# Hybrid transformer forward pass with recurrent and attention mixers and feed-forward layers

A Trainium2 kernel in Tile, and a series of changes to it. Each change is traced through the code, then its result is given.

Activations are kept as eight 128-row tiles `xr[i]`, with a feature-major copy held as high and low float32r halves in `Feat`; `mm3` multiplies each split pair with three matmuls accumulated in PSUM. Weights come from HBM through `raw`, are split by ScalarE and VectorE, and feed TensorE, while VectorE and ScalarE evacuate the `a` and `b` PSUM tiles. `pipe` issues the stages of a row tile at fixed lags, and generators such as `qk`, `first4` and `front` spread projection work between attention steps or start a feed-forward early. `run_ffn` walks groups of feed-forward slices: `front` makes the hidden slice, and `down_tile` with `add` accumulates the previous group into `xr`. Semaphores follow from the traced reads and writes of each tile, and a tag's slots are handed out in the order of first writes.

## The inputs

The reference program's inputs, by name, type and shape:

~~~text
x: float32 [1, 1024, 1024]
even_w_in: float32 [1, 1024, 2048]
even_b_in: float32 [1, 2048]
even_conv_w: float32 [1, 31, 512]
even_conv_b: float32 [1, 512]
even_cnorm_g: float32 [1, 512]
even_cnorm_b: float32 [1, 512]
even_lru_conv_w: float32 [1, 4, 512]
even_lru_conv_b: float32 [1, 512]
even_w_a: float32 [1, 8, 64, 64]
even_b_a: float32 [1, 512]
even_w_x: float32 [1, 8, 64, 64]
even_b_x: float32 [1, 512]
even_lru_lambda: float32 [1, 512]
even_w_out: float32 [1, 1024, 1024]
odd_w_qkv: float32 [1, 1024, 3072]
odd_lambda_q1: float32 [1, 64]
odd_lambda_k1: float32 [1, 64]
odd_lambda_q2: float32 [1, 64]
odd_lambda_k2: float32 [1, 64]
odd_subln_g: float32 [1, 128]
odd_w_out: float32 [1, 1024, 1024]
mix_ln_g: float32 [2, 1024]
mix_ln_b: float32 [2, 1024]
ffn_w_gate: float32 [2, 1024, 2816]
ffn_w_up: float32 [2, 1024, 2816]
ffn_w_down: float32 [2, 2816, 1024]
ffn_ln_g: float32 [2, 1024]
ffn_ln_b: float32 [2, 1024]
c_2: float32 [1, 1024]
w_ada_2: float32 [1, 1024, 6144]
b_ada_2: float32 [1, 6144]
w_in_2: float32 [1, 1024, 2064]
b_gate_2: float32 [1, 16]
mlstm_norm_w_2: float32 [1, 512]
w_out_2: float32 [1, 1024, 1024]
ln1_g_2: float32 [1, 1024]
ln1_b_2: float32 [1, 1024]
w_ff1_2: float32 [1, 1024, 4096]
b_ff1_2: float32 [1, 4096]
w_ff2_2: float32 [1, 4096, 1024]
b_ff2_2: float32 [1, 1024]
ln2_g_2: float32 [1, 1024]
ln2_b_2: float32 [1, 1024]
~~~

## The kernel

This version passes the check below. Parts that the changes do not touch are left out, as marked.

~~~python
import math
from contextlib import ExitStack
import numpy as np
import concourse.bass as bass
import concourse.tile as tile
from concourse import mybir
from concourse.masks import make_identity
F32 = mybir.dt.float32
F32R = mybir.dt.float32r
BF16 = mybir.dt.bfloat16
AF = mybir.ActivationFunctionType
ALU = mybir.AluOpType
AX = mybir.AxisListType
P = 128
S = 1024
D = 1024
KT = D // P
NTT = S // P
H512 = 512
EPS = 1e-5
DN_ALPHA = 4.0 ** 0.25
ALPHA2 = 2.0 ** 0.25
LAMBDA_INIT = 0.8 - 0.6 * math.exp(-0.3)
NF1 = 2816 // P
NF2 = 4096 // P
NEG = -1.0e30
LATE = 0
L2 = 2
DV = 1
LEAD = 2
FA, FB, FC = (4, 4, 3, 3, 3, 3, 2, 2), (3, 3, 3, 3, 2, 2, 1, 0), (3, 3, 2, 2, 2, 2, 1, 1)
ND2 = (2,) * 8
TS, TS0, TSM, T2 = True, False, True, 3
SE, SO, S2, S3, S4 = 1, 0, 1, 0, 1
NMV, N2 = 0, 1
LE, LO = 2, 2
LV, LF, TV, TF = 6, 4, 5, 3
COLS = {}
_n = 0
for _name, _w in (
    ("b_in", 16), ("conv_w", 124), ("conv_b", 4), ("cnorm_g", 4), ("cnorm_b", 4),
    ("lconv_w", 16), ("lconv_b", 4), ("b_a", 4), ("b_x", 4), ("lam", 4),
    ("subln_g", 1), ("b_ff1", 32), ("norm_w", 4), ("lqk", 4),
    ("c", 8), ("b_ada", 16), ("mix_g0", 8), ("mix_b0", 8), ("ffn_g0", 8), ("ffn_b0", 8), ("mix_g1", 8),
    ("mix_b1", 8),
):
    COLS[_name] = _n
    _n += _w
NCOL = _n
ROWS = ["mix_g0", "mix_b0", "ffn_g0", "ffn_b0", "mix_g1", "mix_b1", "ffn_g1", "ffn_b1",
        "ln1_g", "ln1_b", "ln2_g", "ln2_b", "b_ff2", "b_gate"] + [f"ada{m}" for m in range(6)]
def half(h):
    return slice(h * H512, (h + 1) * H512)
def blk(i):
    return slice(i * P, (i + 1) * P)
class Feat:
    def __init__(self, net):
        self.net, self.halves = net, [None, None]
    def __getitem__(self, h):
        if self.halves[h] is None:
            self.halves[h] = self.net.x16("xh"), self.net.x16("xl")
        return self.halves[h]
    def rows(self, k, i):
        hi, lo = self[i // 4]
        return hi[:, k, blk(i % 4)], lo[:, k, blk(i % 4)]
class Net:
    def __init__(self, ctx, tc, A):
# ... lines 68 to 70 left out
        pool = lambda name, bufs, **k: ctx.enter_context(tc.tile_pool(name=name, bufs=bufs, **k))
# ... lines 72 to 81 left out
        self.ident = self.cst.tile([P, P], F32, name="ident")
        make_identity(nc, self.ident)
        self.col = self.cst.tile([P, NCOL], F32, name="col")
        nc.sync.dma_start(self.col, A["cols"])
        self.ones = self.cst.tile([P, P], F32, name="ones")
        nc.gpsimd.memset(self.ones, 1.0)
        self.mhalf = self.cst.tile([P, 8], F32, name="mhalf")
        nc.gpsimd.memset(self.mhalf, -0.5)
    def name(self, s):
        self.n += 1
        return f"{s}_{self.n}"
    def c(self, name, i=0):
        k = COLS[name] + i
        return self.col[:, k:k + 1]
    def u(self, name, shape=(P, D), dt=F32):
        return self.up.tile(list(shape), dt, tag="u", name=self.name(name))
    def x16(self, name, shape=(P, KT, H512), dt=F32R):
        return self.xp.tile(list(shape), dt, tag="x", name=self.name(name))
    def small(self, name, w):
        return self.mp.tile([P, w], F32, tag=f"s{w}", name=self.name(name), bufs=16 if w <= 2 else (6 if w <= 8 else (2 if w > 16 else 1)))
    def tmp(self, name, bufs=3):
        return self.mp.tile([P, H512], F32, tag="t512", name=self.name(name), bufs=bufs)
    def pa(self, name):
        return self.psa.tile([P, H512], F32, tag="a", name=self.name(name))
    def pb(self, name):
        return self.psb.tile([P, D], F32, tag="b", name=self.name(name))
    def split(self, hi, lo, src):
        self.nc.scalar.copy(hi, src)
        self.nc.vector.tensor_sub(lo, src, hi.bitcast(F32))
    def raw(self, src, shape=(P, D)):
        r = self.rp.tile(list(shape), F32, tag="raw", name=self.name("raw"))
        self.nc.sync.dma_start(r, src)
        return r
    def wpair(self, r, shape=(P, D), pool=False):
        if pool:
            hi, lo = self.u("wh", shape, F32R), self.u("wl", shape, F32R)
        else:
            hi = self.wp.tile(list(shape), F32R, tag="w", name=self.name("wh"))
            lo = self.wp.tile(list(shape), F32R, tag="w", name=self.name("wl"))
        self.split(hi, lo, r)
        return hi, lo
    def weight(self, src, shape=(P, KT, P), pool=False):
        return self.wpair(self.raw(src, shape), shape, pool)
    def mm3(self, out, l, r, first, last):
        mm = self.nc.tensor.matmul
        mm(out, l[0], r[0], start=first, stop=False)
        mm(out, l[0], r[1], start=False, stop=False)
        mm(out, l[1], r[0], start=False, stop=last)
    def feat_steps(self, out, w, x, h):
        for k in range(KT):
            self.mm3(out, (w[0][:, k, :], w[1][:, k, :]),
                     (x[h][0][:, k, :], x[h][1][:, k, :]), k == 0, k == KT - 1)
            if k % 2:
                yield
    def feat(self, out, w, x, h):
        for _ in self.feat_steps(out, w, x, h):
            pass
    def gb(self, g, b):
        t = []
        for n in (g, b):
            r = ROWS.index(n)
            t.append(self.u("gb"))
            self.nc.sync.dma_start(t[-1], self.A["rows"][r:r + 1, :].to_broadcast([P, D]))
        return t
    def rsqrt(self, out, var, scale, eps):
        nc = self.nc
        nc.gpsimd.tensor_scalar(out, var, scale, eps, op0=ALU.mult, op1=ALU.add)
        nc.gpsimd.tensor_tensor(out, out, self.mhalf[:, :out.shape[-1]], op=ALU.pow)
    def stats(self, t, n):
        nc = self.nc
        parts = (n + H512 - 1) // H512
        st = self.mp.tile([P, parts, 6], F32, tag=f"bn{parts}", name=self.name("st"), bufs=6)
        for j in range(parts):
            nc.vector.bn_stats(st[:, j, :], t[:, j * H512:min(n, (j + 1) * H512)])
        mv = self.small("mv", 2)
        nc.vector.bn_aggr(mv, st)
        rs = self.small("rs", 1)
        self.rsqrt(rs, mv[:, 1:2], 1.0, EPS)
        return mv, rs
    def sum_of(self, t):
        a = self.sums[id(t)] = self.small("sum", 1)
        return a
    def ln_stats(self, t):
        a = self.sums.pop(id(t), None)
        if a is None:
            mv, rs = self.stats(t, D)
            self.moments[id(t)] = mv[:, 0:1], rs, 1.0
            return
        nc = self.nc
        nm, sq, rs = self.small("nm", 1), self.small("sq", 1), self.small("rs", 1)
        (nc.vector if NMV else nc.gpsimd).tensor_scalar(nm, a, -1.0 / D, None, op0=ALU.mult)
        junk = self.mp.tile([P, D], BF16, tag="t512", name=self.name("junk"), bufs=3)
        nc.scalar.activation(junk, t, AF.Square, bias=nm, accum_out=sq)
        self.rsqrt(rs, sq, 1.0 / D, EPS)
        self.moments[id(t)] = nm, rs, -1.0
    def ln_apply(self, t, gb=None, eng=None, out=None, acc=False, on_dve=False):
        nc = self.nc
        o = t if out is None else out
        mu, rs, sign = self.moments.pop(id(t))
        if gb is not None and eng is None:
            nc.vector.scalar_tensor_tensor(o, t, mu, gb[0], op0=ALU.subtract if sign > 0 else ALU.add, op1=ALU.mult)
            nc.vector.scalar_tensor_tensor(o, o, rs, gb[1], op0=ALU.mult, op1=ALU.add,
# ... lines 184 to 186 left out
        else:
# ... lines 188 to 190 left out
            if gb is not None:
                eng[0].tensor_mul(o, o, gb[0])
                eng[1].tensor_add(o, o, gb[1])
    def pipe(self, stages, tiles=range(NTT)):
        n = len(tiles)
        for t in range(n + max(lag for lag, _ in stages)):
            for lag, f in stages:
                if 0 <= t - lag < n:
                    f(tiles[t - lag])
# ... lines 200 to 222 left out
    def cols(self, name, n=KT):
        k = COLS[name]
        return self.col[:, k:k + n]
    def load_w_out(self, src, k0):
        w = self.x16("woh", (P, 4, D)), self.x16("wol", (P, 4, D))
        for k in range(4):
            r = self.raw(src[:, k0 + k, :])
            self.split(w[0][:, k, :], w[1][:, k, :], r)
        return w
    def y_tile(self):
        y = self.u("y", (P, 2, 4, P), F32R)
        return y[:, 0], y[:, 1]
    def rows_half(self, p, y, w, h, first=True):
        for k in range(4):
            self.mm3(p, (y[0][:, k, :], y[1][:, k, :]),
                     (w[0][:, k, half(h)], w[1][:, k, half(h)]), first and k == 0, k == 3)
    def rows_out(self, y, w):
        p = self.pb("yo")
        for h in range(2):
            self.rows_half(p[:, half(h)], y, w, h)
        return p
    def softplus_small(self, out, y, w, z):
        nc = self.nc
        nc.vector.tensor_scalar_add(z, y, 2.0)
        nc.vector.reciprocal(z, z)
        nc.vector.tensor_mul(z, z, y)
        nc.vector.tensor_mul(w, z, z)
        nc.vector.tensor_scalar_mul(out, w, 1.0 / 17.0)
        for d in (15, 13, 11, 9, 7, 5, 3):
            nc.vector.scalar_tensor_tensor(out, out, 1.0 / d, w, op0=ALU.add, op1=ALU.mult)
        nc.vector.scalar_tensor_tensor(out, out, 1.0, z, op0=ALU.add, op1=ALU.mult)
        nc.vector.tensor_scalar_mul(out, out, 2.0)
    def mixer_even(self, xr, xn, start):
# ... lines 256 to 277 left out
        ca = self.cst.tile([P, 8], F32, name="ca")
        nc.vector.tensor_scalar_mul(ca[:, 0:4], sp, 8.0)
        nc.vector.tensor_scalar_mul(ca[:, 4:8], sp, -8.0)
        def proj(t, evac):
            w = self.weight(A["w_in0"][t])
            for h in range(2):
                p = self.pa("pi")
                self.feat(p, w, x, h)
                evac(p, h)
        ga = [self.u("ga") for _ in range(4)]
# ... lines 288 to 291 left out
        def a_proj(c):
            g = ga[c]
            def gate(p, h):
                nc.scalar.activation(g[:, half(h)], p, AF.Sigmoid, bias=self.c("b_in", 4 + c))
            def val(p, h):
                nc.vector.scalar_tensor_tensor(g[:, half(h)], p, self.c("b_in", c), g[:, half(h)],
                                               op0=ALU.add, op1=ALU.mult)
# ... lines 299 to 302 left out
            for h in range(2):
                for w, evac in zip(w0, (gate, val)):
                    p = self.pa("pi")
                    self.feat(p, w, x, h)
                    evac(p, h)
        def conv(c, h):
            lo_, hi_ = h * H512, (h + 1) * H512
            nc.vector.tensor_scalar(co[c][:, lo_:hi_], ga[c][:, lo_:hi_], self.c("conv_w", 31 * c + 30),
                                    self.c("conv_b", c), op0=ALU.mult, op1=ALU.add)
            for s in range(1, 31):
                a = max(lo_, s)
                nc.vector.scalar_tensor_tensor(
                    co[c][:, a:hi_], ga[c][:, a - s:hi_ - s], self.c("conv_w", 31 * c + 30 - s),
                    co[c][:, a:hi_], op0=ALU.mult, op1=ALU.add)
        def r_proj(c):
            rec = recs[c] = self.u("rec")
            def evr(p, h):
                nc.scalar.activation(rec[:, half(h)], p, AF.Identity, bias=self.c("b_in", 12 + c))
            proj(12 + c, evr)
        def lru(c):
# ... lines 323 to 329 left out
            for h in range(2):
                for j, (dst, b) in enumerate(((r, "b_a"), (ig, "b_x"))):
                    p = self.pb("pg")[:, 0:H512]
                    nc.tensor.matmul(p, wg[:, 4 * j + c, :], rc[:, half(h)], start=True, stop=True)
                    nc.scalar.activation(dst[:, half(h)], p, AF.Sigmoid, bias=self.c(b, c))
            nc.scalar.activation(a, r, AF.Exp, scale=ca[:, 4 + c:5 + c])
            nc.scalar.activation(r, r, AF.Tanh, scale=ca[:, c:c + 1])
            nc.gpsimd.tensor_mul(ig, ig, rc)
            nc.scalar.activation(rc, a, AF.Square)
# ... lines 339 to 343 left out
        def g_proj(c):
            g = self.u("gel")
            def evg(p, h):
                nc.scalar.activation(g[:, half(h)], p, AF.Gelu_apprx_tanh, bias=self.c("b_in", 8 + c))
            proj(8 + c, evg)
            rec = recs[c]
            nc.gpsimd.tensor_mul(g, g, rec)
            hi, lo = self.u("ybh", dt=F32R), self.u("ybl", dt=F32R)
            nc.scalar.copy(hi, g)
            nc.vector.tensor_sub(lo, g, hi.bitcast(F32))
            yb.append((hi, lo))
# ... lines 355 to 364 left out
        wb, wa = (self.load_w_out(A["w_out0"], k) for k in (4, 0))
        for i in range(NTT):
            xr.append(self.u("xr"))
            nc.sync.dma_start(xr[i], A["x"][blk(i), :])
        def rows_b(p, i, last):
            for h in range(2):
                for c in range(4):
                    self.mm3(p[:, half(h)], (yb[c][0][:, blk(i)], yb[c][1][:, blk(i)]),
                             (wb[0][:, c, half(h)], wb[1][:, c, half(h)]), c == 0, last and c == 3)
        def prod_b(i):
            p = self.pb("yo")
            rows_b(p, i, True)
            nc.vector.scalar_tensor_tensor(xr[i], xr[i], DN_ALPHA, p, op0=ALU.mult, op1=ALU.add)
        ys, st = {}, {}
        norm, feat = self.mixer_end(xr, xn, "mix_g0", "mix_b0")
        def prep0(i):
            p = self.pa("pt")
            for c in range(4):
                nc.tensor.transpose(p[:, blk(c)], co[c][:, blk(i)], self.ident)
            mv, rs = self.stats(p, H512)
            t = st[i] = self.tmp("t")
            nc.vector.tensor_scalar(t, p, mv[:, 0:1], rs, op0=ALU.subtract, op1=ALU.mult)
        def prep1(i):
            p, t = self.pa("pt"), st[i]
            for c in range(4):
                nc.tensor.transpose(p[:, blk(c)], t[:, blk(c)], self.ident)
            t = self.tmp("t")
            for c in range(4):
                nc.scalar.activation(t[:, blk(c)], p[:, blk(c)], AF.Silu, scale=self.c("cnorm_g", c),
                                     bias=self.c("cnorm_b", c))
            ys[i] = self.y_tile()
            self.split(*ys[i], t.rearrange("p (c t) -> p c t", c=4))
        def prod_ab(i):
            p, y = self.pb("yo"), ys.pop(i)
            rows_b(p, i, False)
            for h in range(2):
                self.rows_half(p[:, half(h)], y, wa, h, False)
            nc.vector.scalar_tensor_tensor(xr[i], xr[i], DN_ALPHA, p, op0=ALU.mult, op1=ALU.add,
                                           accum_out=self.sum_of(xr[i]) if SE else None)
        def prod_a(i):
            p = self.rows_out(ys.pop(i), wa)
            nc.vector.scalar_tensor_tensor(xr[i], xr[i], 1.0, p, op0=ALU.mult, op1=ALU.add,
                                           accum_out=self.sum_of(xr[i]) if SE else None)
        for c in range(2):
            conv(c, 1)
        pre = [(0, prep0), (1, prep1)]
        self.pipe(pre + [(2, prod_ab), (2, lambda i: prod_b(i + 4)), (3, norm)], range(4))
        for c in range(2, 4):
            conv(c, 1)
        def more(i):
            if i == NTT - 1:
                for _ in range(3):
                    start()
        self.pipe(pre + [(0, lambda i: feat(i - 4)), (LE, prod_a), (LE, more), (LE + 1, norm), (LE + 2, feat)],
                  range(4, 8))
    def mixer_end(self, xr, xn, g, b):
        def norm(i):
            self.ln_stats(xr[i])
            self.ln_apply(xr[i])
        def feat(i):
            self.to_feat(xr[i], i, xn, self.cols(g), self.cols(b), small=TSM)
        return norm, feat
    def affine(self, xr, g, b):
        gb = self.gb(g, b)
        for t in xr:
            self.nc.vector.tensor_mul(t, t, gb[0])
            self.nc.vector.tensor_add(t, t, gb[1])
    def down_tile(self, i, hs, ws):
        p = self.pb("dn")
        for j, (hh, hl) in enumerate(hs):
            for h in range(2):
                self.mm3(p[:, half(h)], (hh[:, blk(i)], hl[:, blk(i)]),
                         (ws[j][0][:, half(h)], ws[j][1][:, half(h)]),
                         j == 0, j == len(hs) - 1)
        return p
    def until(self, gen):
        for r in gen:
            if r is not None:
                return r
    def run_ffn(self, nf, front, down_weight, add, stages, tail, side=None, begin=None, ahead=(), late=LATE):
        if tail == 3:
            groups = [[0]] + [[f, f + 1] for f in range(1, nf - 3, 2)] + [[nf - 3, nf - 2, nf - 1]]
        else:
            groups = [[f, f + 1] for f in range(0, nf, 2)]
        begun = {}
        calls = iter(ahead)
        def start():
            f = next(calls)
            begun.setdefault(f, front(f))
            next(begun[f])
        yield start
        ready, rest = None, []
        for grp in groups:
            hs = []
            for n, f in enumerate(grp):
                gen = begun.get(f) or front(f)
                hs.append(self.until(gen))
                if grp is not groups[-1] or n < len(grp) - late:
                    self.until(gen)
                else:
                    rest.append(gen)
                if f == 0 and begin is not None:
                    begin()
                if side is not None:
                    for _ in range(3):
                        next(side, None)
                if n == 0 and ready is not None:
                    for i in range(NTT):
                        add(i, self.down_tile(i, *ready), False)
                    ready = None
            ready = (hs, [down_weight(f) for f in grp])
        if side is not None:
            for _ in side:
                pass
        def down(i):
            if i == 4:
                for gen in rest:
                    self.until(gen)
            add(i, self.down_tile(i, *ready), True)
        self.pipe(stages + [(0, down)])
        yield
    def ffn(self, x, xr, layer, stages, tail, side=None):
        nc, A = self.nc, self.A
        wgu, wdn = A[f"w_gu{layer}"], A[f"w_dn{layer}"]
        done = [False] * NTT
        def front(f):
            wg = self.weight(wgu[f, :, 0])
            wu = self.weight(wgu[f, :, 1])
            hh, hl = self.u("hh", dt=F32R), self.u("hl", dt=F32R)
            for h in range(2):
                pg = self.pa("pg")
                self.feat(pg, wg, x, h)
                yield
                pu = self.pa("pu")
                self.feat(pu, wu, x, h)
                t = self.tmp("t")
                nc.scalar.activation(t, pg, AF.Silu)
                nc.vector.tensor_mul(t, t, pu)
                self.split(hh[:, half(h)], hl[:, half(h)], t)
                yield hh, hl
        def add(i, p, last):
            nc.vector.scalar_tensor_tensor(xr[i], xr[i], 1.0 if done[i] else DN_ALPHA, p, op0=ALU.mult, op1=ALU.add,
                                           accum_out=self.sum_of(xr[i]) if last else None)
            done[i] = True
        return self.run_ffn(NF1, front, lambda f: self.weight(wdn[f], (P, D), True), add, stages, tail, side,
                            lambda: self.affine(xr, f"mix_g{layer}", f"mix_b{layer}"), (0, 0, 1))
    def tail(self, xr, g, b, after):
        st = {}
        x = Feat(self)
        def norm(i):
            self.ln_stats(xr[i])
            self.ln_apply(xr[i])
        def feat(i):
            if i == 0:
                st["gb"] = self.gb(g, b)
            self.to_feat(xr[i], i, x, self.cols(g), self.cols(b), small=TS0)
            self.nc.vector.tensor_mul(xr[i], xr[i], st["gb"][0])
            self.nc.vector.tensor_add(xr[i], xr[i], st["gb"][1])
        return [(TV, lambda i: after(i, x)), (TF, feat), (1, norm)], x
    def odd_start(self):
        nc, A = self.nc, self.A
        self.spill = self.dram.tile([S, D], F32, name="spill")
        c0 = COLS["lqk"]
        pr = self.small("pr", 2)
        nc.vector.tensor_mul(pr, self.col[:, c0:c0 + 2], self.col[:, c0 + 2:c0 + 4])
        pl = self.pa("pl")
        nc.tensor.matmul(pl[:, 0:2], self.ones, pr, start=True, stop=True)
        ex = self.small("ex", 2)
        es = self.small("es", 2)
# ... lines 534 to 537 left out
        self.nlam = self.cst.tile([P, 1], F32, name="nlam")
        nc.vector.tensor_sub(self.nlam, ex[:, 1:2], ex[:, 0:1])
        nc.vector.tensor_scalar_add(self.nlam, self.nlam, -LAMBDA_INIT)
    def v_weights(self, pair):
        return [self.weight(self.A["w_v"][pair, :, 4 * j:4 * j + 4, :], (P, 4, 2 * P)) for j in range(2)]
    def v_tile(self, x, w, v, i):
        p = self.pa("pv")
        for k in range(KT):
            self.mm3(p[:, :256], x.rows(k, i),
                     (w[k // 4][0][:, k % 4, :], w[k // 4][1][:, k % 4, :]), k == 0, k == KT - 1)
            if k % 4 == 3:
                yield
        self.nc.scalar.copy(v[i // 4][:, i % 4, :], p[:, :256])
    def odd_after(self, xr):
        st = {}
        def after(i, x):
            if i == 0:
                self.odd_start()
                st["w"] = self.v_weights(0)
                st["v"] = self.v0 = [self.u("v", (P, 4, 2 * P)) for _ in range(2)]
            self.nc.sync.dma_start(self.spill[blk(i), :], xr[i])
            for _ in self.v_tile(x, st["w"], st["v"], i):
                pass
        return after
    def mixer_odd(self, x, xr, xn, start):
        nc, A = self.nc, self.A
        spill, nlam = self.spill, self.nlam
        od = self.dram.tile([S, D], F32, name="od")
        cos, sin = self.u("cos"), self.u("sin")
        nc.sync.dma_start(cos, A["rope"][0])
        nc.sync.dma_start(sin, A["rope"][1])
        qkt, vt, ohs = {}, {0: self.v0}, {}
        def qk(hd):
            sq = [self.u("sq", dt=F32R) for _ in range(2)]
            hh = [self.u("kh", dt=F32R) for _ in range(2)]
            kl = self.u("kl", dt=F32R)
            qkt[hd] = sq, hh, kl
            ws = {}
            order = [(w, h) for w in range(2) for h in range(2)]
            if hd == 7:
                order.sort(key=lambda e: e[1])
            for which, h in order:
                if which not in ws:
                    ws[which] = self.weight(A["w_qk"][2 * hd + which])
                w = ws[which]
                p = self.pa("pq")
                yield from self.feat_steps(p, w, x, h)
                cs = half(h)
                t1, t2 = self.tmp("t1"), self.tmp("t2")
                for m in range(4):
                    o = 32 * (m ^ 1)
                    nc.scalar.copy(t2[o:o + 32, :], p[32 * m:32 * m + 32, :])
                nc.vector.tensor_mul(t1, p, cos[:, cs])
                nc.vector.tensor_mul(t2, t2, sin[:, cs])
                nc.vector.tensor_add(t1, t1, t2)
                for m in range(2):
                    a, b = slice(64 * m, 64 * m + 64), slice(64 * (1 - m), 64 * (1 - m) + 64)
                    if which == 0:
                        nc.scalar.copy(sq[m][a, cs], t1[a, :])
                        nc.vector.tensor_sub(sq[m][b, cs], t1[a, :], sq[m][a, cs].bitcast(F32))
                    else:
                        nc.scalar.copy(hh[m][a, cs], t1[a, :])
                        nc.scalar.copy(hh[m][b, cs], t1[a, :])
                        nc.vector.tensor_sub(kl[a, cs], t1[a, :], hh[m][a, cs].bitcast(F32))
                if hd == 7 and (which, h) == (1, 0):
                    out["w0"] = self.load_w_out(A["w_out1"], 0)
        def vals(pair, part):
            if part == 0:
                vals.w = self.v_weights(pair)
                vt[pair] = [self.u("v", (P, 4, 2 * P)) for _ in range(2)]
            for i in range(4 * part, 4 * part + 4):
                yield from self.v_tile(x, vals.w, vt[pair], i)
        stage = {}
        def scores(hd, i):
            sq, hh, kl = qkt[hd]
            n = P * (i + 1)
            pm, l = [], self.small("l", 2)
            for m in range(2):
                a = slice(64 * m, 64 * m + 64)
                p = self.pb("sc")
                for s in range(0, n, H512):
                    e = min(n, s + H512)
                    nc.tensor.matmul(p[:, s:e], sq[m][:, blk(i)], hh[m][:, s:e], start=True, stop=False)
                    nc.tensor.matmul(p[:, s:e], sq[m][a, blk(i)], kl[a, s:e], start=False, stop=True)
                nc.vector.memset(p[0:64, n - 64:n], NEG)
                mx = self.small("mx", 1)
                nc.vector.reduce_max(mx, p[:, :n], axis=AX.X)
                nc.vector.tensor_scalar_mul(mx, mx, -0.125)
                e_ = self.u("e")
                nc.scalar.activation(e_[:, :n], p[:, :n], AF.Exp, bias=mx, scale=0.125,
                                     accum_out=l[:, m:m + 1])
                pm.append(e_)
            r = self.small("r", 2)
            nc.vector.reciprocal(r, l)
            cf = self.small("cf", 1)
            nc.vector.scalar_tensor_tensor(cf, l[:, 0:1], nlam, r[:, 1:2], op0=ALU.mult, op1=ALU.mult)
            nc.vector.scalar_tensor_tensor(pm[0][:, :n], pm[1][:, :n], cf, pm[0][:, :n],
                                           op0=ALU.mult, op1=ALU.add)
            stage[hd, i] = pm[0], r
        def trans(hd, i):
            pm, r = stage[hd, i]
            ats = []
            for j in range(0, i + 1, 4):
                je = min(i + 1, j + 4)
                pt = self.pa("pt")
                for b in range(j, je):
                    nc.tensor.transpose(pt[:, blk(b - j)], pm[:, blk(b)], self.ident)
                at = self.tmp("at")
                nc.scalar.copy(at[:, :(je - j) * P], pt[:, :(je - j) * P])
                ats.append(at)
            stage[hd, i] = ats, r
        def pv(hd, i):
# ... lines 650 to 652 left out
            if i == 0:
                ohs[hd] = self.u("oh", (P, NTT, P))
            oh = ohs[hd]
            po = self.pa("po")
# ... lines 657 to 660 left out
            ss = self.small("ss", 1)
            nc.scalar.activation(sq_, po[:, 0:P], AF.Square, scale=r[:, 0:1], accum_out=ss)
            rs = self.small("rs", 1)
            self.rsqrt(rs, ss, 1.0 / P, EPS)
            nc.vector.tensor_scalar(rs, rs, r[:, 0:1], 1.0 - LAMBDA_INIT, op0=ALU.mult, op1=ALU.mult)
            nc.vector.tensor_scalar_mul(oh[:, i, :], po[:, 0:P], rs)
            if i == NTT - 1 and hd < 7:
                nc.sync.dma_start(od[:, hd * P:(hd + 1) * P].rearrange("(i p) d -> p i d", p=P), oh)
        out = {}
        otile = {}
        def heads4(i, h0):
            o = self.u("o", (P, H512))
            n = 4 if h0 == 0 else 3
            nc.sync.dma_start(o[:, 0:n * P], od[blk(i), h0 * P:(h0 + n) * P])
            pt = self.pa("pt")
            for k in range(4):
                nc.tensor.transpose(pt[:, blk(k)], o[:, blk(k)] if k < n else ohs[7][:, i, :], self.ident)
            yh, yl = otile[i] = self.y_tile()
            p3 = pt.rearrange("p (k t) -> p k t", k=4)
            nc.scalar.mul(yh, p3, self.c("subln_g"))
            nc.vector.scalar_tensor_tensor(yl, p3, self.c("subln_g"), yh.bitcast(F32),
                                           op0=ALU.mult, op1=ALU.subtract)
        def first4():
            w = out["w0"]
            heads4(0, 0)
            for i in range(NTT):
                y = otile.pop(i)
                xr.append(self.u("xr"))
                nc.sync.dma_start(xr[i], spill[blk(i), :])
                for h in range(2):
                    p = self.pa("pw")
                    self.rows_half(p, y, w, h)
                    nc.vector.scalar_tensor_tensor(xr[i][:, half(h)], xr[i][:, half(h)], DN_ALPHA, p,
                                                   op0=ALU.mult, op1=ALU.add)
                    if h == 0 and i < NTT - 1:
                        heads4(i + 1, 0)
                    yield
            out["w"] = self.load_w_out(A["w_out1"], 4)
        def o_prod(i):
            p = self.rows_out(otile.pop(i), out["w"])
            nc.vector.scalar_tensor_tensor(xr[i], xr[i], 1.0, p, op0=ALU.mult, op1=ALU.add,
                                           accum_out=self.sum_of(xr[i]) if SO else None)
        for _ in qk(0):
            pass
        steps = [(hd, i) for hd in range(8) for i in range(NTT)]
        shares = [FA] * 6 + [FB, FC]
        for n in range(LEAD):
            scores(*steps[n])
        last = first4()
        fill = iter(())
        for n, (hd, i) in enumerate(steps):
            if i == 0:
                if hd < 7:
                    for _ in fill:
                        pass
                def filler(hd=hd):
                    if hd < 7:
                        yield from qk(hd + 1)
                    if hd < 6:
                        yield from vals(hd // 2 + 1, hd % 2)
                    else:
                        for _ in last:
                            yield
                fill = filler()
                left = list(shares[hd])
            if n + LEAD < len(steps):
                if steps[n + LEAD][1] == 0:
                    assert sum(left[:i]) >= 16
                scores(*steps[n + LEAD])
            k = left[i]
            for _ in range((k + 1) // 2):
                next(fill, None)
            trans(hd, i)
            for _ in range(k // 2):
                next(fill, None)
            pv(hd, i)
        for _ in last:
            pass
        norm, feat = self.mixer_end(xr, xn, "mix_g1", "mix_b1")
        def more(i):
            if i == NTT - 1:
                for _ in range(3):
                    start()
        self.pipe([(0, lambda i: heads4(i, 4)), (LO + 2, feat), (LO + 1, norm), (LO, o_prod), (LO, more)])
    def ada(self):
        nc, A = self.nc, self.A
        self.mod = self.cst.tile([P, 16], F32, name="mod")
        self.modd = self.dram.tile([6, D], F32, name="modd")
        ca = self.cst.tile([P, KT], F32, name="cact")
        c0 = COLS["c"]
        nc.scalar.activation(ca, self.col[:, c0:c0 + KT], AF.Silu)
        for m in range(6):
            acc = self.u("acc")
            for k in range(KT):
                yield
                r = self.raw(A["w_ada"][m, :, k, :])
                if k == 0:
                    nc.vector.tensor_scalar_mul(acc, r, ca[:, 0:1])
                else:
                    nc.vector.scalar_tensor_tensor(acc, r, ca[:, k:k + 1], acc, op0=ALU.mult, op1=ALU.add)
            yield
            add = 1.0 if m in (1, 2, 4, 5) else 0.0
            if m < 2:
                p = self.pa("pm")
                for j in range(KT):
                    nc.tensor.matmul(p[:, j:j + 1], acc[:, blk(j)], self.ones[:, 0:1], start=True, stop=True)
                b0 = COLS["b_ada"] + 8 * m
                nc.vector.scalar_tensor_tensor(self.mod[:, 8 * m:8 * m + 8], p[:, 0:8], add,
                                               self.col[:, b0:b0 + 8], op0=ALU.add, op1=ALU.add)
            else:
                p = self.pb("pm")
                for h in range(2):
                    nc.tensor.matmul(p[:, half(h)], self.ones, acc[:, half(h)], start=True, stop=True)
                r = self.rp.tile([P, D], F32, tag="raw", name=self.name("raw"))
                k = ROWS.index(f"ada{m}")
                nc.sync.dma_start(r[0:1, :], A["rows"][k:k + 1, :])
                nc.vector.scalar_tensor_tensor(r[0:1, :], p[0:1, :], add, r[0:1, :], op0=ALU.add, op1=ALU.add)
                nc.sync.dma_start(self.modd[m:m + 1, :], r[0:1, :])
    def mod_row(self, m):
        r = self.u("mrow")
        self.nc.sync.dma_start(r, self.modd[m:m + 1, :].to_broadcast([P, D]))
        return r
    def b2_tail(self, xr):
        nc, A = self.nc, self.A
        self.spill2 = self.dram.tile([S, D], F32, name="spill2")
        st, x = {}, Feat(self)
        def norm1(i):
            if i == 0:
                st["gb"] = self.gb("ffn_g1", "ffn_b1")
            self.ln_apply(xr[i], st["gb"], acc=True)
            nc.sync.dma_start(self.spill2[blk(i), :], xr[i])
        def norm2(i):
            self.ln_apply(xr[i], on_dve=N2)
        def feat(i):
            if i == 0:
                st["w"] = self.v2_weights(0)
                self.v1 = []
            self.to_feat(xr[i], i, x, self.mod[:, 8:16], self.mod[:, 0:8], ND2[i], TS)
        def vals(i):
            self.v2_tile(x, st["w"], i, 0)
        stats = lambda i: self.ln_stats(xr[i])
        return [(1, stats), (L2, stats), (LV, vals), (LF, feat), (1, norm1), (L2, norm2)], x
    def v2_weights(self, q):
        return [self.weight(self.A["w_v2"][q, :, 4 * j:4 * j + 4, :], (P, 4, 2 * P)) for j in range(2)]
    def v2_tile(self, x, w, i, q):
# ... lines 806 to 810 left out
        while h < 2:
            n = 4 * i + 2 * q + h
            run = min(2 - h, 7 - n % 7)
            if n // 7 == len(self.v1):
                t = self.u("v1", (P, 7, P + 1))
                self.nc.gpsimd.memset(t[:, :, P:P + 1], 1.0)
                self.v1.append(t)
            self.nc.scalar.copy(self.v1[n // 7][:, n % 7:n % 7 + run, 0:P],
                                p[:, h * P:(h + run) * P].rearrange("p (h d) -> p h d", d=P))
            h += run
    def block2_mix(self, x):
        nc, A = self.nc, self.A
        spill, v1 = self.spill2, self.v1
        ogd = self.dram.tile([4, P, S], F32, name="ogd")
        zd = self.dram.tile([4, P, S], F32, name="zd")
        yfd = self.dram.tile([4, P, S], F32, name="yfd")
        def vv(j, h):
            n = 4 * j + h
            return v1[n // 7][:, n % 7, :]
        gr = self.u("gr")
        w = self.weight(A["w_g2"], (P, KT, 40))
        for h in range(2):
            p = self.pa("pg")
            for k in range(KT):
                self.mm3(p[0:40, :], (w[0][:, k, :], w[1][:, k, :]),
                         (x[h][0][:, k, :], x[h][1][:, k, :]), k == 0, k == KT - 1)
            nc.scalar.copy(gr[0:40, half(h)], p[0:40, :])
        wv = self.v2_weights(1)
        self.v2_tile(x, wv, 0, 1)
        gt_ = self.u("gt", (P, 8, P))
        f3 = lambda t: t.rearrange("p (t g) -> p t g", g=8)
        n64 = iter(range(14))
        def s64():
            k = next(n64)
            return gt_[:, k // 2, 64 * (k % 2):64 * (k % 2) + 64]
        g0 = self.small("g0", 16)
        r13 = ROWS.index("b_gate")
        nc.sync.dma_start(g0, A["rows"][r13:r13 + 1, 0:16].to_broadcast([P, 16]))
        pt = self.pa("pt")
        for i in range(NTT):
            nc.tensor.transpose(pt[:, 40 * i:40 * i + 40], gr[0:40, blk(i)], self.ident[0:40, 0:40])
        p3 = pt[:, 0:320].rearrange("p (t g) -> p t g", g=40)
# ... lines 853 to 866 left out
        RI, RF = self.u("RI"), self.u("RF")
        for src, dst in ((gf, RF), (gi, RI)):
# ... lines 869 to 874 left out
            for c in range(8):
                nc.tensor.matmul(p[0:8, blk(c)], f3(zf)[:, c, :], self.ident, start=True, stop=False)
                nc.tensor.matmul(p[0:8, blk(c)], f3(zb)[:, 7 - c, :], jrev, start=False, stop=True)
            nc.scalar.copy(dst[0:8, :], p[0:8, :])
        ch = lambda t: t[0:8, :].rearrange("p (c t) -> p c t", t=P)
        mk = self.u("mk")
        nc.gpsimd.memset(mk[0:8, :], 1.0)
        nc.gpsimd.memset(ch(mk)[:, :, 0:1], 0.0)
        B, M = self.u("B"), self.u("M")
        ST = self.u("ST")
# ... lines 885 to 912 left out
        TM = [self.u("TM", (P, 8, P)) for _ in range(2)]
        sm, sw = self.u("sm", (P, 8, P), F32R), self.u("sw", (P, 4, P), F32R)
        cm = self.u("cm")
        def proj_steps(t, evac):
            w = self.weight(A["w_in2"][t])
            for h in range(2):
                p = self.pa("pi")
                self.feat(p, w, x, h)
                evac(p, h)
                yield
        def proj(t, evac):
            for _ in proj_steps(t, evac):
                pass
        kq = [self.u("kq") for _ in range(4)]
        kT, qT = kq[:2], kq[2:]
        def kq_proj(t):
            proj(t, lambda p, h: nc.scalar.mul(kq[t][:, half(h)], p, 0.125 if t >= 2 else 1.0))
# ... lines 930 to 945 left out
        CC, SS = cm[:, 256:384], cm[:, 384:512]
# ... lines 947 to 978 left out
        C = [self.u("C", (P, 7, P + 1)) for _ in range(4)]
# ... lines 980 to 1003 left out
                def evz(p, h):
                    z = self.tmp("z")
                    nc.scalar.activation(z, p, AF.Identity, accum_out=zs[:, 2 * g + h:2 * g + h + 1])
                    nc.sync.dma_start(zd[g, :, half(h)], z)
                yield from proj_steps(4 + g, evz)
            for g in range(4):
                def evo(p, h):
                    t = self.tmp("og")
                    nc.scalar.activation(t, p, AF.Sigmoid)
                    nc.sync.dma_start(ogd[g, :, half(h)], t)
# ... lines 1014 to 1024 left out
        H = {}
# ... lines 1026 to 1141 left out
        def gather(i):
# ... lines 1143 to 1150 left out
            for h in range(4):
                st = self.mp.tile([P, 6], F32, tag="bn4", name=self.name("st"), bufs=4)
# ... lines 1153 to 1183 left out
        def norm1(i):
            self.ln_apply(xr[i], gb, acc=S3)
        def norm2(i):
            t = self.u("h2")
            self.ln_apply(xr[i], rows, (nc.gpsimd, nc.gpsimd), t)
            h2.append(t)
# ... lines 1190 to 1192 left out
    def block2_ff(self, xr, h2, out):
# ... lines 1194 to 1204 left out
        def front(f):
            w1 = self.weight(A["w_f1"][f])
            hh, hl = self.u("hh", dt=F32R), self.u("hl", dt=F32R)
            for h in range(2):
                p = self.pa("pf")
                self.feat(p, w1, x, h)
                t = self.tmp("t")
                nc.scalar.activation(t, p, AF.Relu, bias=self.c("b_ff1", f))
                nc.vector.tensor_mul(t, t, t)
                self.split(hh[:, half(h)], hl[:, half(h)], t)
                yield hh, hl
        def down_weight(f):
            r = self.raw(A["w_f2"][f])
            nc.gpsimd.tensor_mul(r, r, g2)
            return self.wpair(r, pool=True)
        def add(i, p, last):
            nc.vector.scalar_tensor_tensor(xr[i], xr[i], 1.0 if cnt[i] else ALPHA2, p, op0=ALU.mult, op1=ALU.add,
                                           accum_out=self.sum_of(xr[i]) if last and S4 else None)
            if cnt[i] == 2:
                nc.gpsimd.tensor_add(xr[i], xr[i], b2)
            cnt[i] += 1
        def norm(i):
            if i == 0:
                st["gb"] = self.gb("ln2_g", "ln2_b")
            self.ln_apply(xr[i], st["gb"])
            nc.sync.dma_start(out[blk(i), :], xr[i])
# ... lines 1231 to 1240 left out
    def tiles(w, n):
        k, m = w.shape
        return f(w.reshape(k // P, P, m // n, n).transpose(2, 1, 0, 3))
    def kmaj(w):
        return f(w.reshape(w.shape[0] // P, P, w.shape[1]).transpose(1, 0, 2))
# ... lines 1246 to 1267 left out
    def put(name, a):
        a = a.reshape(P, -1) if a.ndim == 2 else a.reshape(-1, P).T
        col[:, COLS[name]:COLS[name] + a.shape[1]] = a
# ... lines 1271 to 1354 left out
def kernel(**inputs):
# ... lines 1356 to 1359 left out
    A = {}
    for n, a in arrays.items():
        A[n] = nc.dram_tensor(n, a.shape, mybir.dt.from_np(a.dtype), kind="ExternalInput").ap()
    out = nc.dram_tensor("y", (S, D), F32, kind="ExternalOutput").ap()
# ... lines 1364 to 1368 left out
~~~

## The check

Each version is built for the chip and then run in the instruction-level simulator with its race detector on. The run must end, and the outputs must be finite and agree with the reference within bounds. A version can fail by a data race (a PSUM bank conflict among them), a semaphore race, a deadlock, NaN or inf, wrong values, a read of memory that it has not written, or a refusal by the build. The simulator fills memory that was never written with NaN and refuses most reads of bytes that still belong to an earlier tile. Tile gives a tile its slot at its first write; tiles of one tag take their slots in the order in which the code first writes them, while other ready work may be reordered; a deadlock over slots is found when the kernel is built.

## Change 1, to the kernel above

~~~diff
--- before.py
+++ after.py
@@ -28,10 +28,13 @@
 L2 = 2
 DV = 1
 LEAD = 2
-FA, FB, FC = (4, 4, 3, 3, 3, 3, 2, 2), (3, 3, 3, 3, 2, 2, 1, 0), (3, 3, 2, 2, 2, 2, 1, 1)
+FA, FB, FC = (4, 4, 3, 3, 3, 3, 2, 2), (4, 4, 4, 4, 1, 2, 2, 2), (2, 2, 2, 2, 1, 1, 1, 1)
 ND2 = (2,) * 8
 TS, TS0, TSM, T2 = True, False, True, 3
 SE, SO, S2, S3, S4 = 1, 0, 1, 0, 1
+NC1 = 0
+AF0, AS = 8, (0, 0, 0)
+ME, MO = (0, 1, 2), (1, 0, 2)
 NMV, N2 = 0, 1
 LE, LO = 2, 2
 LV, LF, TV, TF = 6, 4, 5, 3
@@ -405,18 +408,15 @@
             p = self.rows_out(ys.pop(i), wa)
             nc.vector.scalar_tensor_tensor(xr[i], xr[i], 1.0, p, op0=ALU.mult, op1=ALU.add,
                                            accum_out=self.sum_of(xr[i]) if SE else None)
-        for c in range(2):
+        for c in range(NC1):
             conv(c, 1)
         pre = [(0, prep0), (1, prep1)]
         self.pipe(pre + [(2, prod_ab), (2, lambda i: prod_b(i + 4)), (3, norm)], range(4))
-        for c in range(2, 4):
+        for c in range(NC1, 4):
             conv(c, 1)
-        def more(i):
-            if i == NTT - 1:
-                for _ in range(3):
-                    start()
-        self.pipe(pre + [(0, lambda i: feat(i - 4)), (LE, prod_a), (LE, more), (LE + 1, norm), (LE + 2, feat)],
-                  range(4, 8))
+        more = lambda i: start() if i == NTT - 1 else None
+        self.pipe(pre + [(0, lambda i: feat(i - 4)), (LE, prod_a), (LE + ME[0], more), (LE + ME[1], more),
+                         (LE + ME[2], more), (LE + 1, norm), (LE + 2, feat)], range(4, 8))
     def mixer_end(self, xr, xn, g, b):
         def norm(i):
             self.ln_stats(xr[i])
@@ -429,6 +429,7 @@
         for t in xr:
             self.nc.vector.tensor_mul(t, t, gb[0])
             self.nc.vector.tensor_add(t, t, gb[1])
+            yield
     def down_tile(self, i, hs, ws):
         p = self.pb("dn")
         for j, (hh, hl) in enumerate(hs):
@@ -447,11 +448,13 @@
         else:
             groups = [[f, f + 1] for f in range(0, nf, 2)]
         begun = {}
-        calls = iter(ahead)
+        calls, shares = iter(ahead), iter(AS)
         def start():
             f = next(calls)
             begun.setdefault(f, front(f))
             next(begun[f])
+            for _ in range(next(shares)):
+                next(begin, None)
         yield start
         ready, rest = None, []
         for grp in groups:
@@ -464,7 +467,11 @@
                 else:
                     rest.append(gen)
                 if f == 0 and begin is not None:
-                    begin()
+                    for _ in range(AF0):
+                        next(begin, None)
+                if f == 1 and begin is not None:
+                    for _ in begin:
+                        pass
                 if side is not None:
                     for _ in range(3):
                         next(side, None)
@@ -507,7 +514,7 @@
                                            accum_out=self.sum_of(xr[i]) if last else None)
             done[i] = True
         return self.run_ffn(NF1, front, lambda f: self.weight(wdn[f], (P, D), True), add, stages, tail, side,
-                            lambda: self.affine(xr, f"mix_g{layer}", f"mix_b{layer}"), (0, 0, 1))
+                            self.affine(xr, f"mix_g{layer}", f"mix_b{layer}"), (0, 0, 1))
     def tail(self, xr, g, b, after):
         st = {}
         x = Feat(self)
@@ -580,14 +587,15 @@
                 if which not in ws:
                     ws[which] = self.weight(A["w_qk"][2 * hd + which])
                 w = ws[which]
+                scale = 1.0 if which else 0.125
                 p = self.pa("pq")
                 yield from self.feat_steps(p, w, x, h)
                 cs = half(h)
                 t1, t2 = self.tmp("t1"), self.tmp("t2")
                 for m in range(4):
                     o = 32 * (m ^ 1)
-                    nc.scalar.copy(t2[o:o + 32, :], p[32 * m:32 * m + 32, :])
-                nc.vector.tensor_mul(t1, p, cos[:, cs])
+                    nc.scalar.mul(t2[o:o + 32, :], p[32 * m:32 * m + 32, :], scale)
+                nc.vector.scalar_tensor_tensor(t1, p, scale, cos[:, cs], op0=ALU.mult, op1=ALU.mult)
                 nc.vector.tensor_mul(t2, t2, sin[:, cs])
                 nc.vector.tensor_add(t1, t1, t2)
                 for m in range(2):
~~~

The change redistributes FB and FC, issues all second-half conv calls after the first pipe, spreads the even mixer's start calls, makes affine a generator stepped by run_ffn, and multiplies the q projection by 0.125 in qk. Two things are to be checked: whether affine has covered every tile of xr before the first add, and whether the logits reaching Exp in scores carry the 0.125 exactly once.

`affine` yields after each tile, `xr` has 8 tiles and `AF0` is 8, so `for _ in range(AF0):` at `f == 0` issues all 8 multiply and add pairs. The first group is `[0]` or `[0, 1]`, and `ready` is `None` throughout it. `add` is first called in the second group, after `affine` has run dry. Every tile is covered before its first `add`.

For `which == 0`, `scale` is 0.125 in both `nc.scalar.mul(t2[o:o + 32, :], p[32 * m:32 * m + 32, :], scale)` and the product with `cos[:, cs]`, so `sq` holds 0.125 q; k keeps 1.0. The PSUM tile `p` in `scores` is therefore already 0.125 q·k.

`scores` still computes `nc.vector.tensor_scalar_mul(mx, mx, -0.125)` and passes `scale=0.125` to `AF.Exp`. The Trainium skill's page "ScalarE: Activation LUTs" gives an activation as func(scale * in + bias), so q·k enters with 0.125 * 0.125 = 1/64 instead of 1/8. Bias and input agree, so the exponents stay finite and at most zero, but all eight heads get a flattened softmax and wrong attention weights.

Verdict: it gives wrong values.

Result: the version gave wrong values.

~~~text
output 0 (1, 1024, 1024): relative error 7.904e-01 (under 2e-2 is asked for); farthest at (0, 39, 899): 7.124253749847412 for -8.381922721862793
~~~

## Change 2, to the kernel above

~~~diff
--- before.py
+++ after.py
@@ -28,7 +28,7 @@
 L2 = 2
 DV = 1
 LEAD = 2
-FA, FB, FC = (4, 4, 3, 3, 3, 3, 2, 2), (3, 3, 3, 3, 2, 2, 1, 0), (3, 3, 2, 2, 2, 2, 1, 1)
+FA, FB, FC = (4, 4, 3, 3, 3, 3, 2, 2), (4, 4, 4, 4, 1, 2, 2, 2), (2, 2, 2, 2, 1, 1, 1, 1)
 ND2 = (2,) * 8
 TS, TS0, TSM, T2 = True, False, True, 3
 SE, SO, S2, S3, S4 = 1, 0, 1, 0, 1
~~~

The change redistributes the filler steps of heads 6 and 7 in FB and FC, so that more of them fall in head 6 and fewer in head 7. Two things are to be checked: whether the qk(7) steps that scores(7, 0) reads are issued before it, and whether the u slots suffice for the xr, o and y tiles that first4 writes earlier, beside those still live.

`feat_steps` yields 4 times and `qk(7)` runs it 4 times, so the 17th `next(fill, None)` of head 6 finishes the last rotation. `scores(7, 0)` is issued at step (6, 6), after 4+4+4+4+1+2 = 19 such calls, which also satisfies `assert sum(left[:i]) >= 16`. All of `qkt[7]` is written before that read, and `out["w0"]`, set on the 9th call, precedes `first4`, which begins on the 17th.

`first4` begins at (6, 4), just after the last reads of `cos` and `sin`. When `scores(6, 7)` writes, the live `u` tiles are 5 of `qk(6)`, 5 of `qk(7)`, 2 `v`, 1 `oh`, 4 `e`, 1 `xr` and 2 `y`: 20. In head 7, `scores(7, 5)` comes after 13 steps of `first4`: 5 + 2 + 1 + 4 plus 7 `xr` and 2 `y` make 21. `scores(7, 6)` has 8 `xr` and 1 `y`, again 21.

The version it starts from holds the same 21 at `scores(7, 7)`, also after 13 steps, so slot demand does not rise. Each `o` ends with its own transposes.

Verdict: it passes the check.

Result: the version passed the check.

## Change 3, on top of change 2

~~~diff
--- before.py
+++ after.py
@@ -32,6 +32,9 @@
 ND2 = (2,) * 8
 TS, TS0, TSM, T2 = True, False, True, 3
 SE, SO, S2, S3, S4 = 1, 0, 1, 0, 1
+NC1 = 0
+AF0, AS = 8, (0, 0, 0)
+ME, MO = (0, 1, 2), (1, 0, 2)
 NMV, N2 = 0, 1
 LE, LO = 2, 2
 LV, LF, TV, TF = 6, 4, 5, 3
@@ -405,18 +408,15 @@
             p = self.rows_out(ys.pop(i), wa)
             nc.vector.scalar_tensor_tensor(xr[i], xr[i], 1.0, p, op0=ALU.mult, op1=ALU.add,
                                            accum_out=self.sum_of(xr[i]) if SE else None)
-        for c in range(2):
+        for c in range(NC1):
             conv(c, 1)
         pre = [(0, prep0), (1, prep1)]
         self.pipe(pre + [(2, prod_ab), (2, lambda i: prod_b(i + 4)), (3, norm)], range(4))
-        for c in range(2, 4):
+        for c in range(NC1, 4):
             conv(c, 1)
-        def more(i):
-            if i == NTT - 1:
-                for _ in range(3):
-                    start()
-        self.pipe(pre + [(0, lambda i: feat(i - 4)), (LE, prod_a), (LE, more), (LE + 1, norm), (LE + 2, feat)],
-                  range(4, 8))
+        more = lambda i: start() if i == NTT - 1 else None
+        self.pipe(pre + [(0, lambda i: feat(i - 4)), (LE, prod_a), (LE + ME[0], more), (LE + ME[1], more),
+                         (LE + ME[2], more), (LE + 1, norm), (LE + 2, feat)], range(4, 8))
     def mixer_end(self, xr, xn, g, b):
         def norm(i):
             self.ln_stats(xr[i])
@@ -429,6 +429,7 @@
         for t in xr:
             self.nc.vector.tensor_mul(t, t, gb[0])
             self.nc.vector.tensor_add(t, t, gb[1])
+            yield
     def down_tile(self, i, hs, ws):
         p = self.pb("dn")
         for j, (hh, hl) in enumerate(hs):
@@ -447,11 +448,13 @@
         else:
             groups = [[f, f + 1] for f in range(0, nf, 2)]
         begun = {}
-        calls = iter(ahead)
+        calls, shares = iter(ahead), iter(AS)
         def start():
             f = next(calls)
             begun.setdefault(f, front(f))
             next(begun[f])
+            for _ in range(next(shares)):
+                next(begin, None)
         yield start
         ready, rest = None, []
         for grp in groups:
@@ -464,7 +467,11 @@
                 else:
                     rest.append(gen)
                 if f == 0 and begin is not None:
-                    begin()
+                    for _ in range(AF0):
+                        next(begin, None)
+                if f == 1 and begin is not None:
+                    for _ in begin:
+                        pass
                 if side is not None:
                     for _ in range(3):
                         next(side, None)
@@ -507,7 +514,7 @@
                                            accum_out=self.sum_of(xr[i]) if last else None)
             done[i] = True
         return self.run_ffn(NF1, front, lambda f: self.weight(wdn[f], (P, D), True), add, stages, tail, side,
-                            lambda: self.affine(xr, f"mix_g{layer}", f"mix_b{layer}"), (0, 0, 1))
+                            self.affine(xr, f"mix_g{layer}", f"mix_b{layer}"), (0, 0, 1))
     def tail(self, xr, g, b, after):
         st = {}
         x = Feat(self)
@@ -580,14 +587,15 @@
                 if which not in ws:
                     ws[which] = self.weight(A["w_qk"][2 * hd + which])
                 w = ws[which]
+                scale = 1.0 if which else 0.125
                 p = self.pa("pq")
                 yield from self.feat_steps(p, w, x, h)
                 cs = half(h)
                 t1, t2 = self.tmp("t1"), self.tmp("t2")
                 for m in range(4):
                     o = 32 * (m ^ 1)
-                    nc.scalar.copy(t2[o:o + 32, :], p[32 * m:32 * m + 32, :])
-                nc.vector.tensor_mul(t1, p, cos[:, cs])
+                    nc.scalar.mul(t2[o:o + 32, :], p[32 * m:32 * m + 32, :], scale)
+                nc.vector.scalar_tensor_tensor(t1, p, scale, cos[:, cs], op0=ALU.mult, op1=ALU.mult)
                 nc.vector.tensor_mul(t2, t2, sin[:, cs])
                 nc.vector.tensor_add(t1, t1, t2)
                 for m in range(2):
@@ -621,10 +629,9 @@
                     nc.tensor.matmul(p[:, s:e], sq[m][a, blk(i)], kl[a, s:e], start=False, stop=True)
                 nc.vector.memset(p[0:64, n - 64:n], NEG)
                 mx = self.small("mx", 1)
-                nc.vector.reduce_max(mx, p[:, :n], axis=AX.X)
-                nc.vector.tensor_scalar_mul(mx, mx, -0.125)
+                nc.vector.reduce_max(mx, p[:, :n], axis=AX.X, negate=True)
                 e_ = self.u("e")
-                nc.scalar.activation(e_[:, :n], p[:, :n], AF.Exp, bias=mx, scale=0.125,
+                nc.scalar.activation(e_[:, :n], p[:, :n], AF.Exp, bias=mx,
                                      accum_out=l[:, m:m + 1])
                 pm.append(e_)
             r = self.small("r", 2)
@@ -737,11 +744,9 @@
         for _ in last:
             pass
         norm, feat = self.mixer_end(xr, xn, "mix_g1", "mix_b1")
-        def more(i):
-            if i == NTT - 1:
-                for _ in range(3):
-                    start()
-        self.pipe([(0, lambda i: heads4(i, 4)), (LO + 2, feat), (LO + 1, norm), (LO, o_prod), (LO, more)])
+        more = lambda i: start() if i == NTT - 1 else None
+        self.pipe([(0, lambda i: heads4(i, 4)), (LO + MO[0], more), (LO + 2, feat), (LO + 1, norm), (LO, o_prod),
+                   (LO + MO[1], more), (LO + MO[2], more)])
     def ada(self):
         nc, A = self.nc, self.A
         self.mod = self.cst.tile([P, 16], F32, name="mod")
~~~

The change moves the 0.125 from scores into the q side of qk, negates the maximum inside reduce_max, spreads start calls over pipe steps in both mixers, defers conv calls, and makes affine a generator. Two things are to be checked: whether Exp's input and its bias mx carry the same single 0.125, and whether each start reads only halves of x that feat has already filled.

With `which == 0`, both `t2` and `t1` take `scale` 0.125, so `sq` holds 0.125 times the rotated q; k is built with 1.0. The tile `p` in `scores` is 0.125 q·k. `reduce_max` with `negate=True` leaves minus the maximum of that same tile in `mx`, and `AF.Exp` adds `mx` with no further scale. Input and bias both carry one 0.125, a power of two, so the high and low split only shifts exponents.

The three `start` calls follow `(0, 0, 1)`: `pg` of slice 0, `pu` of slice 0, `pg` of slice 1, all with h = 0, hence tiles 0 to 3. In the even mixer they fire at t = 5, 6, 7, while `feat(i - 4)` ran at t = 0 to 3. In the odd mixer they fire at t = 9, 10, 11, after `feat` at t = 4 to 7. `AS` is all zeros, so none steps `begin`.

`range(AF0)` walks `affine` over 8 tiles before any `add`, and every `conv(c, 1)` precedes the second pipe, the first to read columns 512 to 1023.

Verdict: it passes the check.

Result: the version passed the check.

## Change 4, on top of change 3

~~~diff
--- before.py
+++ after.py
@@ -467,11 +467,7 @@
                 else:
                     rest.append(gen)
                 if f == 0 and begin is not None:
-                    for _ in range(AF0):
-                        next(begin, None)
-                if f == 1 and begin is not None:
-                    for _ in begin:
-                        pass
+                    begin()
                 if side is not None:
                     for _ in range(3):
                         next(side, None)
@@ -514,7 +510,7 @@
                                            accum_out=self.sum_of(xr[i]) if last else None)
             done[i] = True
         return self.run_ffn(NF1, front, lambda f: self.weight(wdn[f], (P, D), True), add, stages, tail, side,
-                            self.affine(xr, f"mix_g{layer}", f"mix_b{layer}"), (0, 0, 1))
+                            lambda: self.affine(xr, f"mix_g{layer}", f"mix_b{layer}"), (0, 0, 1))
     def tail(self, xr, g, b, after):
         st = {}
         x = Feat(self)
~~~

The change has ffn pass run_ffn a lambda that calls affine, and has run_ffn call begin() once at f == 0, in place of stepping a generator at f == 0 and f == 1. Two things are to be checked: whether affine's multiplies and adds on every xr tile are issued before the first add, and whether start never passes a non-iterator begin to next.

In the version it starts from, `affine` contains `yield`, so calling it only builds a generator object; its body runs when something iterates it. Here `begin` is `lambda: self.affine(xr, f"mix_g{layer}", f"mix_b{layer}")`, and the one use in `run_ffn` at `f == 0` is `begin()`, whose return value is dropped. Neither `self.gb(g, b)` nor any of the 8 pairs of `tensor_mul` and `tensor_add` is issued.

`start` still has `next(begin, None)`, which a lambda could not serve. Its loop is `range(next(shares))` with `AS` equal to `(0, 0, 0)`, so the three calls each loop zero times and that place holds.

The first `add` then forms `DN_ALPHA * xr[i] + p` from tiles that `norm` only normalised. The product `p` does come from `x`, where `to_feat` received `self.cols(g)` and `self.cols(b)`, so the feed-forward sees the gained and shifted values while the residual path lacks `mix_g` and `mix_b`. The bytes were written, so nothing is NaN; the residual sum is simply wrong in both layers.

Verdict: it gives wrong values.

Result: the version gave wrong values.

~~~text
output 0 (1, 1024, 1024): relative error 2.155e-01 (under 2e-2 is asked for); farthest at (0, 805, 262): -7.254672527313232 for 1.1440321207046509
~~~

## Change 5, on top of change 3

~~~diff
--- before.py
+++ after.py
@@ -587,15 +587,14 @@
                 if which not in ws:
                     ws[which] = self.weight(A["w_qk"][2 * hd + which])
                 w = ws[which]
-                scale = 1.0 if which else 0.125
                 p = self.pa("pq")
                 yield from self.feat_steps(p, w, x, h)
                 cs = half(h)
                 t1, t2 = self.tmp("t1"), self.tmp("t2")
                 for m in range(4):
                     o = 32 * (m ^ 1)
-                    nc.scalar.mul(t2[o:o + 32, :], p[32 * m:32 * m + 32, :], scale)
-                nc.vector.scalar_tensor_tensor(t1, p, scale, cos[:, cs], op0=ALU.mult, op1=ALU.mult)
+                    nc.scalar.copy(t2[o:o + 32, :], p[32 * m:32 * m + 32, :])
+                nc.vector.tensor_mul(t1, p, cos[:, cs])
                 nc.vector.tensor_mul(t2, t2, sin[:, cs])
                 nc.vector.tensor_add(t1, t1, t2)
                 for m in range(2):
~~~

The change removes the scale factor from qk, so that t2 is filled by a plain copy and t1 by tensor_mul with cos for both q and k. Two things are to be checked: whether t1 and t2 carry the same factor where they are added, and whether the logits that scores passes to Exp, and their bias mx, carry the 0.125 once.

For q and k alike, `t2` is filled by `nc.scalar.copy(t2[o:o + 32, :], p[32 * m:32 * m + 32, :])` and `t1` by `nc.vector.tensor_mul(t1, p, cos[:, cs])`. Both terms of `nc.vector.tensor_add(t1, t1, t2)` carry the factor 1, so the rotation itself is consistent, and `sq`, `hh` and `kl` hold unscaled q and k.

The matmuls in `scores` therefore leave plain q·k in `p`. `reduce_max` with `negate=True` stores minus its maximum in `mx`, and the activation is `AF.Exp, bias=mx,` with no `scale` argument, since the version it starts from had moved the 0.125 into `qk`. No other line between the projection and `AF.Exp` multiplies by it: the later use of `l`, `r` and `cf` only normalises and combines the two maps.

The exponent is q·k minus its maximum instead of one eighth of that. It never exceeds zero, so everything stays finite, but every logit difference is 8 times too large. Each softmax row is far too peaked, and the attention output of all eight heads is wrong.

Verdict: it gives wrong values.

Result: the version gave wrong values.

~~~text
output 0 (1, 1024, 1024): relative error 1.016e+00 (under 2e-2 is asked for); farthest at (0, 791, 426): 8.472079277038574 for -9.800552368164062
~~~
